# A change to a kernel

A Trainium2 kernel in raw Bass. Each change is traced through the code before it is run; then its result is given, and at the end why.

## The inputs

From the reference program:

~~~python
D_MODEL = 1024
BATCH = 1
SEQ = 256
DEPTH = 1
DEC_BATCH = 8
DEC_SEQ = 1
PAST_LEN = 2048
PAGE_SIZE = 128
SSD_HEADS = 16
SSD_HEADDIM = 64
SSD_D = SSD_HEADS * SSD_HEADDIM
SSD_GROUPS = 2
D_STATE = 128
CONV_W = 4
CONV_DIM = SSD_D + 2 * SSD_GROUPS * D_STATE
SSD_CHUNK = 64
HG_HEADS = 8
HG_DK = 128
HG_DV = 128
HG_D = HG_HEADS * HG_DV
HG_CHUNK = 32
D_MIX = SSD_D + HG_D
IN_SPLITS = (SSD_D, CONV_DIM, SSD_HEADS, HG_HEADS * HG_DK, HG_HEADS * HG_DK, HG_D, HG_D)
IN_COLS = sum(IN_SPLITS)
N_EGROUPS = 4
EXPERTS_PER_GROUP = 4
N_EXPERTS = N_EGROUPS * EXPERTS_PER_GROUP
EXPERT_FF = 512
TOP_K = 2
PLE_DIM = 256
EPS = 1e-6
kernel_name = 'hybrid_ssd_hgrn2_hmoe_decode_step'
~~~

The reference program's inputs, by name, type and shape:

~~~text
x_prompt: float32 [1, 256, 1024]
x_sample: float32 [8, 1, 1024]
state_ssm: float32 [1, 8, 16, 64, 128]
state_conv: float32 [1, 8, 3, 1536]
state_hgrn: float32 [1, 8, 8, 128, 128]
p_prompt: float32 [1, 1, 256, 256]
p_sample: float32 [1, 8, 1, 256]
norm_mix_w: float32 [1, 1024]
w_in: float32 [1, 1024, 6672]
conv_w: float32 [1, 4, 1536]
conv_b: float32 [1, 1536]
dt_bias: float32 [1, 16]
a_log: float32 [1, 16]
d_skip: float32 [1, 16]
ssd_norm_w: float32 [1, 1024]
lb_logits: float32 [2, 1024]
hg_norm_w: float32 [1, 1024]
w_out: float32 [1, 2048, 1024]
norm_ffn_w: float32 [1, 1024]
w_router_group: float32 [1, 1024, 4]
b_router_group: float32 [1, 4]
w_router_expert: float32 [1, 1024, 16]
b_router_expert: float32 [1, 4, 4]
w_exp_gate: float32 [1, 16, 1024, 512]
w_exp_up: float32 [1, 16, 1024, 512]
w_exp_down: float32 [1, 16, 512, 1024]
norm_ple_w: float32 [1, 1024]
w_ple_gate: float32 [1, 1024, 1024]
w_ple_proj: float32 [1, 256, 1024]
final_norm_w: float32 [1024]
~~~

## The kernel

This version passes the check below. Parts that the changes do not touch are left out, as marked.

~~~python
from contextlib import ExitStack
import concourse.bass as bass
import numpy as np
from concourse import mybir
ALU = mybir.AluOpType
ACT = mybir.ActivationFunctionType
AX = mybir.AxisListType
F32 = mybir.dt.float32
BF16 = mybir.dt.bfloat16
P = 128
D = 1024
NP_, NS = 256, 8
T = NP_ + NS
# ... lines 14 to 19 left out
HH, DK, DV = 8, 128, 128
# ... lines 21 to 32 left out
EPS = 1e-6
ARENA = 43400
TOK = [(0, 128), (128, 128), (256, 8)]
BIG = 1e30
C_Z, C_X, C_DT, C_Q = 0, SD, SD + CONV, SD + CONV + H
# ... lines 38 to 44 stand in the diff
LATE_ORDER = [k + 4 * half for k in range(4) for half in range(2)]
K_ID, K_CAUSAL, K_ONES, K_AFTER, K_LM, K_W4 = 0, 128, 256, 512, 640, 640 + 1024
K_IOTA = K_W4 + 4
K_TOK = K_IOTA + 384
K_EPS = K_TOK + 3
K_HALF = K_EPS + 1
K_N = K_HALF + 1
# ... lines 52 to 54 left out
def constants():
    i = np.arange(P)
    row, col = i[:, None], i[None, :]
    c = np.zeros((P, K_N), np.float32)
    c[:, K_ID:K_ID + P] = row == col
    c[:, K_CAUSAL:K_CAUSAL + P] = row <= col
# ... lines 61 to 70 stand in the diff
    c[:, K_EPS] = EPS
    c[:, K_HALF] = i >= CAP
    return np.concatenate([c, np.zeros((P, ZEROS), np.float32)], axis=1)
class JobList:
    def __init__(self):
        self.at = {}
    def add(self, *name):
        self.at[name] = len(self.at)
# ... lines 79 to 101 left out
def make_jobs():
# ... lines 103 to 120 left out
    for tt in range(2):
        for half in range(2):
# ... lines 123 to 131 left out
        a.add("st", i)
    for tt in range(2):
        for half in range(2):
            a.add("vtok", tt, half)
    for half in range(2):
# ... lines 137 to 144 stand in the diff
        if h == Y_NORM_AT:
            for g in range(G):
                a.add("yn", g)
        a.add("proj", P_Z + 2 * h)
        if h:
            for name in ("klt", "o", "sth"):
                a.add(name, h - 1)
        a.add("proj", P_Z + 2 * h + 1)
# ... lines 153 to 158 stand in the diff
        v.add("mix", c)
    a.add("norm", 1)
    v.add("rlog")
    v.add("rt")
    for tt in range(3):
        for half in range(2):
# ... lines 165 to 174 left out
    for tt in range(3):
        for half in range(2):
            (v if tt == 1 else a).add("out", tt, half)
    return a, v
def build(nc, ins, outs, consts):
    ja, jv = make_jobs()
# ... lines 181 to 183 left out
    bc_rows = dram("bc_rows", (NS, 2 * G * N))
    v_rows = dram("v_rows", (NS, HH * DV))
# ... lines 186 to 194 left out
    with ctx:
        def sb(name, shape):
            return ctx.enter_context(nc.sbuf_tensor(name, shape, F32))
        def sem(name):
            return ctx.enter_context(nc.semaphore(name))
        K = sb("K", [P, K_N])
        ident = K[:, K_ID:K_ID + P]
        ones = K[:, K_ONES:K_ONES + P]
        eps = K[:, K_EPS:K_EPS + 1]
# ... lines 204 to 210 left out
        def carve(*shape, at=None):
            if at is not None:
                used[0] = at
            n = int(np.prod(shape))
            v = arena[:, used[0]:used[0] + n]
            used[0] += n
            assert used[0] <= ARENA, used[0]
            if len(shape) == 1:
                return v
            names = "abcd"[:len(shape)]
            return v.rearrange(f"p ({' '.join(names)}) -> p {' '.join(names)}",
                               **{c: s for c, s in zip(names, shape)})
        PR = carve(NPROJ, T)
# ... lines 224 to 245 left out
        convu = carve(CT, NS, 3)
# ... lines 247 to 251 left out
        tail, bcs = rows_a[:, 0:CONV], rows_a[0:NS, CONV:CONV + 2 * G * N]
        EMq = [EM, rows_a[:, 0:4 * 384].rearrange("p (h l) -> p h l", h=4)]
        QK = [carve(2, 8, NP_, at=decode)]
        R = carve(2, NP_)
        L = carve(2, NP_)
# ... lines 257 to 265 stand in the diff
        stage_h = carve(HH, DV, at=early)
        vb = carve(2, HH * DV)
        assert used[0] <= early + CT * T
        vss = stage_h[0:NS, :, :].rearrange("p a b -> p (a b)")
        KK = sq
        ysq, osq, ms = PR[:, P_Z:P_Z + 8], PR[:, P_V:P_V + 8], PR[:, P_Q:P_Q + 8]
# ... lines 272 to 316 left out
        ple_in = ([K[:, K_AFTER + T * c:K_AFTER + T * (c + 1)] for c in range(4)] +
# ... lines 318 to 321 left out
        def small(*shape):
            n = int(np.prod(shape))
# ... lines 324 to 345 left out
        DX = small(NS, KT)
        EX = small(NS, KT)
        xds = small(NS, KT)
        yss = small(NS, KT)
# ... lines 350 to 365 left out
        dtx = sq[0:NS, 0:4, :].rearrange("p a b -> p (a b)")[:, 0:D]
        eax = sq[0:NS, 4:8, :].rearrange("p a b -> p (a b)")[:, 0:D]
        bank = [ctx.enter_context(nc.psum_tensor(f"bank{i}", [P, 512], F32)) for i in range(8)]
        a_full, a_took = sem("a_full"), sem("a_took")
        v_full, v_took = sem("v_full"), sem("v_took")
# ... lines 371 to 393 left out
        u1_ready, u1_used = sem("u1_ready"), sem("u1_used")
        store = sem("store")
        hg_sig, hg_fk = sem("hg_sig"), sem("hg_fk")
        drow_ready = sem("drow_ready")
# ... lines 398 to 404 stand in the diff
        u2_ready = sem("u2_ready")
        y_raw, gate_silu, sq_m, sd_m, mixed = (sem("y_raw"), sem("gate_silu"), sem("sq_m"), sem("sd_m"),
                                               sem("mixed"))
        r_in, r_exp = sem("r_in"), sem("r_exp")
# ... lines 409 to 424 left out
        def _(eng):
            eng.dma_start(K[:, :], consts[:, 0:K_N]).then_inc(ld_k, 16)
            for i, (t0, n) in enumerate(TOK):
# ... lines 428 to 432 left out
            for g, c in enumerate(starts):
# ... lines 434 to 437 left out
            def w_out_group(g):
                if g < 2:
                    eng.wait_ge(a_full, ja["proj", 4 * (11 + g) + 3] + 1)
                else:
                    eng.wait_ge(v_full, jv["mix", 2 * (g - 2) + 1] + 1)
# ... lines 443 to 446 left out
            def weights(m, t, ex, h, p, first):
                for k, (name, slot, full, used_by) in enumerate((
# ... lines 449 to 475 left out
            def ple_weights(done):
                eng.dma_start(ptok[:, 0:2], ins["p_prompt"][0, 0].rearrange("(t p) c -> p t c", p=P)).then_inc(done, 16)
                eng.dma_start(ptok[0:NS, 2], ins["p_sample"][0, :, 0]).then_inc(done, 16)
                eng.dma_start(wpp[:, :], w_pp).then_inc(done, 16)
            eng.wait_ge(v_full, jv["os", HH - 1] + 1)
            eng.wait_ge(a_took, ja["sth", HH - 1] + 1)
# ... lines 482 to 487 stand in the diff
            load_up(1)
            w_out_group(3)
            eng.wait_ge(mixed, KT + HH)
            load_down(1)
            eng.wait_ge(v_full, jv["mix", 5] + 1)
            load_up(2)
            eng.wait_ge(v_full, jv["mix", KT - 1] + 1)
# ... lines 495 to 499 left out
            def load_pairs():
# ... lines 501 to 503 left out
                for k in range(TOP_K):
                    r = pair_rows[k * T:(k + 1) * T]
                    eng.dma_start(pairs[:, 0:2, k], r[0:NP_].rearrange("(t p) d -> p t d", p=P)).then_inc(pair_in, 16)
                    eng.dma_start(pairs[0:NS, 2, k], r[NP_:T]).then_inc(pair_in, 16)
# ... lines 508 to 537 left out
            for tt, (t0, n) in enumerate(TOK):
                if tt == 1:
                    eng.wait_ge(v_took, jv["out", tt, 1] + 1)
# ... lines 541 to 546 left out
        def _(eng):
# ... lines 548 to 570 left out
            eng.wait_ge(v_took, jv["bcs"] + 1)
# ... lines 572 to 586 left out
            def s2_load(b):
                eng.dma_start(S2[:, b % 2], ins["state_hgrn"][0, b].rearrange("h k v -> k h v")).then_inc(s2_in[b % 2], 16)
            def s2_store(b):
                eng.wait_ge(s2_new, HH * (b + 1))
                eng.dma_start(outs[7][0, b].rearrange("h k v -> k h v"), S2[:, b % 2]).then_inc(s2_out[b % 2], 16)
            def vb_load(b):
                eng.dma_start(vb[:, b % 2], v_rows[b:b + 1].to_broadcast([P, HH * DV])).then_inc(vb_in[b % 2], 16)
# ... lines 594 to 608 left out
            for b in range(NS):
                s2_store(b)
                if b + 2 < NS:
                    vb_load(b + 2)
                    eng.wait_ge(v_full, jv["os", b] + 1)
# ... lines 614 to 624 left out
            eng.wait_ge(v_full, jv["mix", KT - 1] + 1)
# ... lines 626 to 676 left out
            eng.wait_ge(v_took, jv["idx"] + 1)
# ... lines 678 to 692 left out
        def _(eng):
            mm = nc.tensor.matmul
# ... lines 695 to 701 left out
            def open_v(*name):
                n = jv[name]
                if n >= 4:
                    eng.wait_ge(v_took, n - 3)
                return bank[4 + n % 4]
# ... lines 707 to 721 left out
            nc.tensor.transpose(open_v("prm")[:, 0:R_N], prow[0:R_N], ident[0:R_N, 0:R_N]).then_inc(v_full, 1)
# ... lines 723 to 740 left out
            nc.tensor.transpose(open_v("prmD")[:, 0:KT], drow[0:KT], ident[0:KT, 0:KT]).then_inc(v_full, 1)
# ... lines 742 to 745 left out
            last.then_inc(v_full, 1)
# ... lines 747 to 753 left out
            last.then_inc(v_full, 1)
# ... lines 755 to 759 left out
            last.then_inc(v_full, 1)
            for g in range(G):
                ps = open_v("cb", g)
                mm(ps[:, 0:NP_], CV[:, KT + g, 0:P], CV[:, KT + G + g, 0:NP_], start=True, stop=True)
                mm(ps[:, NP_:384], CV[:, KT + g, P:NP_], CV[:, KT + G + g, P:NP_], start=True, stop=True
                   ).then_inc(v_full, 1)
            eng.wait_ge(dtx_ready, 2)
            ps = open_v("dts")
            for k, src in enumerate((dtx, eax)):
                for f in range(KT):
                    c = (k * KT + f) * NS
                    last = nc.tensor.transpose(ps[:, c:c + NS], src[:, f * P:(f + 1) * P], ident[0:NS, 0:NS])
            last.then_inc(v_full, 1)
            ps = open_a("btok")
            for tt in range(2):
                for g in range(G):
                    last = nc.tensor.transpose(ps[:, (2 * tt + g) * P:(2 * tt + g + 1) * P],
                                               CV[:, KT + g, tt * P:(tt + 1) * P], ident)
# ... lines 778 to 780 left out
            after = K[:, K_AFTER:K_AFTER + P]
            mm(ps[:, 0:H], after, av[:, 0], start=True, stop=False)
            mm(ps[:, 0:H], ones, av[:, 1], start=False, stop=True)
            mm(ps[:, H:2 * H], after, av[:, 1], start=True, stop=True)
            mm(ps[:, 2 * H:3 * H], after, av[:, 0], start=True, stop=True).then_inc(a_full, 1)
            for i in range(3):
                ps = open_a("tail", i)
                for j in range(4):
                    last = nc.tensor.transpose(ps[0:11, j * P:(j + 1) * P], PR[:, 4 * i + j, NP_ - 3:T], ident)
                last.then_inc(a_full, 1)
            for tt in range(2):
                for half in range(2):
                    ps = open_v("xs", tt, half)
                    for j in range(4):
                        last = nc.tensor.transpose(ps[:, j * P:(j + 1) * P],
                                                   CV[:, 4 * half + j, tt * P:(tt + 1) * P], ident)
                    last.then_inc(v_full, 1)
# ... lines 798 to 804 left out
            def diff(q):
                heads = slice(4 * q, 4 * q + 4)
                eng.wait_ge(am_ready, 2)
                for part, (w, tile) in enumerate(((after, 0), (after, 1), (ones, 1))):
                    ps = open_a("diff", q, part)
                    mm(ps[:, :].rearrange("p (h l) -> p h l", h=4), w, AM[:, tile, heads], start=True, stop=True
                       ).then_inc(a_full, 1)
            def y_pair(f):
                ps = open_v("y", f)
                eng.wait_ge(m_ready, 2 * f + 2)
                pair = [(slice(HD * i, HD * i + HD), slice(HD * (2 * f + i), HD * (2 * f + i) + HD),
                         EMq[f // 2 % 2][:, (2 * f + i) % 4]) for i in range(2)]
                for r, c, m in pair:
                    mm(ps[r, 0:NP_], xdt[:, 0, c], m[:, 0:NP_], start=True, stop=False, skip_group_check=True)
                for r, c, m in pair:
                    last = mm(ps[r, P:NP_], xdt[:, 1, c], m[:, NP_:384], start=False, stop=True, skip_group_check=True)
                last.then_inc(v_full, 1)
# ... lines 822 to 827 left out
            for i in range(2):
                ps = open_a("st", i)
                for j in range(4):
                    f = 4 * i + j
                    for tt in range(2):
                        last = mm(ps[:, j * P:(j + 1) * P], xw[:, tt, f * P:(f + 1) * P],
                                  btok[:, tt, (f // 4) * N:(f // 4 + 1) * N], start=(tt == 0), stop=(tt == 1))
                last.then_inc(a_full, 1)
            for tt in range(2):
                for half in range(2):
                    ps = open_a("vtok", tt, half)
                    for j in range(4):
                        last = nc.tensor.transpose(ps[:, j * P:(j + 1) * P],
                                                   PR[:, P_V + 4 * half + j, tt * P:(tt + 1) * P], ident)
# ... lines 842 to 844 left out
            for half in range(2):
                ps = open_a("vs", half)
                for j in range(4):
                    last = nc.tensor.transpose(ps[0:NS, j * P:(j + 1) * P], PR[:, P_V + 4 * half + j, NP_:T], ident)
                last.then_inc(a_full, 1)
            def levels(h):
# ... lines 851 to 874 stand in the diff
                hc = slice(h * P, (h + 1) * P)
                ps = open_a("klt", h)
                eng.wait_ge(kl_ready, h // 2 + 1)
                for tt in range(2):
# ... lines 879 to 885 stand in the diff
                   ).then_inc(a_full, 1)
                ps = open_a("sth", h)
                eng.wait_ge(a_took, ja["klt", h] + 1)
                for tt in range(2):
                    last = mm(ps[:, 0:DV], klt[:, hl, tt], vtok[:, tt, hc], start=(tt == 0), stop=(tt == 1))
                last.then_inc(a_full, 1)
            for h in range(HH):
# ... lines 893 to 895 left out
                if h == Y_NORM_AT:
                    for g in range(G):
                        ps = open_a("yn", g)
                        eng.wait_ge(sq_m, 1)
                        for j in range(4):
                            last = mm(ps[:, 0:T], ones, ysq[:, 4 * g + j], start=(j == 0), stop=(j == 3))
# ... lines 902 to 913 left out
            def mix(c, ks):
                g = c // 2
                s = (13 + g) % 2
                if 0 in ks:
# ... lines 918 to 920 left out
                    ps = open_v("mix", c)
                ps = bank[4 + jv["mix", c] % 4]
                w = W[:, s].rearrange("p (k c) -> p k c", k=16)
                for k in ks:
                    if c == 0 and k >= KT:
                        eng.wait_ge(mixed, k + 1)
                    x = PR[:, k] if k < KT else PR[:, P_F + k - KT]
                    last = mm(ps[:, 0:T], w[:, k, (c % 2) * P:(c % 2) * P + P], x, start=(k == 0), stop=(k == 15))
# ... lines 929 to 934 stand in the diff
                eng.wait_ge(sq_m, 2 + h // 4)
                mm(ps[:, 0:T], ones, osq[:, h], start=True, stop=True).then_inc(a_full, 1)
            for c in range(2, 4):
                mix(c, range(KT))
            for c in range(4):
                mix(c, range(KT, 16))
            def router_part(k):
                ps = open_v("rlog") if k == 0 else bank[4 + jv["rlog"] % 4]
                eng.wait_ge(norm_done, KT + k + 1)
                last = mm(ps[0:20, 0:T], wr[:, k], hT[:, k], start=(k == 0), stop=(k == KT - 1))
                if k == KT - 1:
                    last.then_inc(v_full, 1)
            def turn_factors(ps, col):
                for i, (t0, n) in enumerate(TOK):
                    last = nc.tensor.transpose(ps[0:n, col + i:col + i + 1], rstd[0:1, 1, t0:t0 + n], ident[0:1, 0:1])
# ... lines 950 to 960 left out
            mm(ps[:, 0:T], ones, sq[:, 0], start=True, stop=True).then_inc(a_full, 1)
            def h_row(i, half):
                t0, n = TOK[i]
                ps = open_a("ht", i, half)
                for j in range(4):
                    last = nc.tensor.transpose(ps[0:n, j * P:(j + 1) * P], hT[:, 4 * half + j, t0:t0 + n], ident)
# ... lines 967 to 969 left out
            ps = open_v("rt")
            eng.wait_ge(v_took, jv["rlog"] + 1)
            for i, (t0, n) in enumerate(TOK):
                nc.tensor.transpose(ps[0:n, 20 * i:20 * i + 20], rstd[0:20, 0, t0:t0 + n], ident[0:20, 0:20])
            eng.wait_ge(a_took, ja["norm", 1] + 1)
            turn_factors(ps, 60).then_inc(v_full, 1)
# ... lines 976 to 978 left out
            def keep_busy(ps, times):
                for _ in range(times):
                    mm(ps[:, :], ident, K[:, 0:512], start=True, stop=True)
            eng.wait_ge(counting_ready, 1)
            eng.wait_ge(mt_ready, 2)
            ps = open_v("cnt")
            up_to, every = counting[:, 0:P], counting[:, P:2 * P]
            mm(ps[:, 0:4 * E], up_to, Mt[:, :, :], start=True, stop=False, skip_group_check=True)
            for i in range(3):
                last = mm(ps[:, E * (i + 1):4 * E].rearrange("p (t e) -> p t e", e=E), every,
                          Mt[:, i:i + 1].to_broadcast([P, 3 - i, E]), start=False, stop=(i == 2), skip_group_check=True)
            last.then_inc(v_full, 1)
            halves = [slice(CAP * c, CAP * c + CAP) for c in range(2)]
            ps = open_v("idx")
            eng.wait_ge(oh_ready, 1)
            for i in range(3):
                for c in range(3):
                    for r in halves:
                        last = mm(ps[r, 0:1], OH[:, 0, i], places[:, i, c:c + 1], start=(i == 0 and c == 0),
                                  stop=(i == 2 and c == 2))
            last.then_inc(v_full, 1)
            def table(name, first, turns):
                ps = open_v("tab", name)
                for t in range(first, turns):
                    eng.wait_ge(oh_ready, t + 1)
                    for i in range(3):
                        for r in halves:
                            last = mm(ps[r, RV * (t - first):RV * (t - first + 1)], OH[:, t, i], rv[:, i, t],
                                      start=(i == 0), stop=(i == 2))
                last.then_inc(v_full, 1)
            def over_table(ps):
                for t in range(2 * E):
                    eng.wait_ge(o_oh_ready, t + 1)
                    for i in range(3):
                        last = mm(ps[:, RV * t:RV * (t + 1)], o_OH[:, t % OH_SLOTS, i], rv[:, i, t % E], start=(i == 0), stop=(i == 2))
                    last.then_inc(o_oh_used if t < 2 * E - 1 else o_tab, 1)
            keep_busy(bank[4 + jv["tab", 0] % 4], 3)
            eng.wait_ge(rv_ready, 1)
            table(0, 0, TAB0)
            def gate(m, t, h, p, wait=True):
# ... lines 1019 to 1023 left out
                for k in range(KT):
                    last = mm(bank[p][:, :], o_xgT[:, p, k], wg[:, k], start=(k == 0), stop=(k == KT - 1))
# ... lines 1026 to 1114 left out
            def halves_act(t):
# ... lines 1116 to 1119 left out
                else:
                    eng.wait_ge(v_took, jv["tab", 1] + 1)
# ... lines 1122 to 1215 left out
            for c in range(KT):
# ... lines 1217 to 1222 left out
                last.then_inc(v_full, 1)
# ... lines 1224 to 1241 left out
            turn_factors(ps, 0).then_inc(v_full, 1)
            for half in range(2):
                out_row(open_v("out", 1, half), 1, half).then_inc(v_full, 1)
# ... lines 1245 to 1247 left out
        def _(eng):
            activation = nc.scalar.activation
            def full(*name):
                n = ja[name]
                eng.wait_ge(a_full, n + 1)
                return bank[n % 4]
# ... lines 1254 to 1277 left out
            def proj(n, func=ACT.Copy):
                activation(PR[:, n], full("proj", n)[:, 0:T], func).then_inc(a_took, 1)
# ... lines 1280 to 1293 left out
            activation(ea[0:NS], av[0:NS, 2], ACT.Exp).then_inc(ea_ready, 1)
            for n in range(P_Q, P_Q + 4):
# ... lines 1296 to 1301 left out
            def f_gates(h):
                ps = full("proj", P_F + h)[:, 0:T]
                activation(KK[:, h], ps, ACT.Sigmoid, scale=-1.0).then_inc(hg_sig, 1)
                activation(PR[:, P_F + h], ps, ACT.Sigmoid).then_inc(a_took, 1)
            eng.wait_ge(v_full, jv["dts"] + 1)
            for n in range(P_Q + 4, P_V + 4):
# ... lines 1308 to 1311 left out
                b = n - (P_Q + 5)
                if not 0 <= b < NS:
# ... lines 1314 to 1322 left out
            eng.wait_ge(s1_new, NS * KT)
# ... lines 1324 to 1326 left out
            for q in range(H // 4):
                if q == 1:
                    eng.wait_ge(tail_out, 32)
                if q >= 2:
                    eng.wait_ge(v_full, jv["y", 2 * (q - 2) + 1] + 1)
                em = EMq[q % 2]
                for part in range(3):
                    ps = full("diff", q, part)[:, :].rearrange("p (h l) -> p h l", h=4)
                    if part < 2:
                        activation(em[:, :, NP_ * part:NP_ * part + P], ps, ACT.Exp).then_inc(a_took, 1)
                    else:
                        for j in range(4):
                            last = activation(em[:, j, P:NP_], ps[:, j], ACT.Exp, bias=rest[:, 4 * q + j:4 * q + j + 1])
# ... lines 1340 to 1343 left out
            eng.wait_ge(v_full, jv["y", KT - 1] + 1)
# ... lines 1345 to 1349 left out
            eng.wait_ge(v_took, jv["y", KT - 1] + 1)
            for half in range(2):
                activation(vss[:, 512 * half:512 * half + 512], full("vs", half)[0:NS, :], ACT.Copy).then_inc(a_took, 1)
            def decode_kv(b):
                eng.wait_ge(vb_in[b % 2], 16 * (b // 2 + 1))
                for h in range(HH):
                    x = vb[:, b % 2, h * DV:(h + 1) * DV]
                    activation(x, x, ACT.Copy, scale=KK[:, h, NP_ + b:NP_ + b + 1]).then_inc(u2_ready, 1)
            def head_take(h):
                hl = h % 2
                if h == 0:
                    eng.wait_ge(st_out, 16)
                activation(klt[:, hl].rearrange("p a b -> p (a b)"), full("klt", h)[:, 0:NP_], ACT.Copy).then_inc(a_took, 1)
                activation(PR[:, P_F + h, 0:NP_], full("o", h)[:, 0:NP_], ACT.Copy).then_inc(a_took, 1)
                if h == 0:
                    eng.wait_ge(vs_out, 16)
                activation(stage_h[:, h], full("sth", h)[:, 0:DV], ACT.Copy).then_inc(a_took, 1)
            eng.wait_ge(hg_fk, 2 * HH)
            decode_kv(0)
            for h in range(HH):
                if h == Y_NORM_AT:
                    eng.wait_ge(y_raw, 1)
                    activation(ysq, PR[:, 0:KT], ACT.Square).then_inc(sq_m, 1)
# ... lines 1373 to 1377 left out
                proj(P_Z + 2 * h, ACT.Silu)
                if h:
                    head_take(h - 1)
                proj(P_Z + 2 * h + 1, ACT.Silu)
# ... lines 1382 to 1388 stand in the diff
            for h in range(HH):
                activation(ms[:, h], full("on", h)[:, 0:T], ACT.Ln, scale=1.0 / DV, bias=eps).then_inc(a_took, 1)
            eng.wait_ge(a_took, ja["on", HH - 1] + 1)
            for i in range(2):
                activation(ms[:, 4 * i:4 * i + 4], ms[:, 4 * i:4 * i + 4], ACT.Exp, scale=-0.5).then_inc(sd_m, 1)
            for c in range(KT):
                square(c, v_took, jv["mix", c] + 1)
# ... lines 1396 to 1445 left out
            for i, (t0, n) in enumerate(TOK):
# ... lines 1447 to 1472 left out
            for c in range(KT):
                eng.wait_ge(v_took, jv["pg", c] + 1)
# ... lines 1475 to 1481 left out
            eng.wait_ge(v_took, jv["sd"] + 1)
# ... lines 1483 to 1488 left out
        def _(eng):
# ... lines 1490 to 1494 left out
            def full(*name):
                n = jv[name]
                eng.wait_ge(v_full, n + 1)
                return bank[4 + n % 4]
            def took(*name):
                eng.wait_ge(v_took, jv[name] + 1)
            def tt(out, a, b, op=ALU.mult):
                return nc.vector.tensor_tensor(out, a, b, op)
# ... lines 1503 to 1508 left out
            def col(r):
# ... lines 1510 to 1513 left out
            def weighted(c, job, row):
                took(job, c)
                ts(hT[:, c], xT[:, c], col(row + c), ALU.mult).then_inc(norm_done, 1)
            def token_factors(k, ps):
                nc.vector.reciprocal(rtok[0:NS, k, 2:3], ps[0:NS, 2:3]).then_inc(rtok_ready, 1)
                return nc.vector.reciprocal(rtok[:, k, 0:2], ps[:, 0:2])
            def norm(k, row):
                eng.wait_ge(a_took, ja["norm", k] + 1)
                link(nc.vector.reciprocal(rstd[:, 0], rstd[:, 1]))
                for ft in range(KT):
                    stt(hT[:, ft], xT[:, ft], col(row + ft), rstd[:, 0], ALU.mult, ALU.mult).then_inc(norm_done, 1)
            nc.vector.tensor_copy(prm[:, 0:R_N], full("prm")[:, 0:R_N]).then_inc(v_took, 1)
# ... lines 1526 to 1534 left out
            nc.vector.tensor_copy(prm[:, R_N:R_N + KT], full("prmD")[:, 0:KT]).then_inc(v_took, 1)
            nc.vector.tensor_copy(convu.rearrange("p c b k -> p (c b k)"), full("cst")[:, 0:288]).then_inc(v_took, 1)
# ... lines 1537 to 1558 left out
            tt(dtr[0:NS, 2], ps[0:NS, 2 * H:3 * H], dtb[0:NS], ALU.add).then_inc(v_took, 1)
# ... lines 1560 to 1576 left out
            nc.vector.tensor_copy(dtx.rearrange("p (h q) -> p h q", q=HD), spread(dtv[0:NS, 2], HD)).then_inc(dtx_ready, 1)
            eng.wait_ge(ea_ready, 1)
            nc.vector.tensor_copy(eax.rearrange("p (h q) -> p h q", q=HD), spread(ea[0:NS], HD)).then_inc(dtx_ready, 1)
            causal = K[:, K_CAUSAL:K_CAUSAL + P].rearrange("p (o s) -> p o s", o=1).to_broadcast([P, H, P])
            nc.vector.tensor_copy(bcs, full("bcs")[0:NS, :]).then_inc(v_took, 1)
            for g in range(G):
                tt(CBm[:, g], full("cb", g)[:, 0:384], K[:, K_CAUSAL:K_CAUSAL + 384]).then_inc(v_took, 1)
            ps = full("dts")
            link(nc.vector.tensor_copy(DX, ps[:, 0:64].rearrange("p (f b) -> p b f", f=KT)))
            nc.vector.tensor_copy(EX, ps[:, 64:128].rearrange("p (f b) -> p b f", f=KT)).then_inc(v_took, 1)
            took("dts")
            tt(xds, CV[:, 0:KT, NP_:T].rearrange("p f b -> p b f"), DX).then_inc(xds_ready, 1)
            for i in range(2):
                for half in range(2):
                    tt(xdt[:, i, 512 * half:512 * half + 512].rearrange("p (h q) -> p h q", q=HD),
                       full("xs", i, half)[:, :].rearrange("p (h q) -> p h q", q=HD),
                       spread(dtv[:, i, 8 * half:8 * half + 8], HD)).then_inc(v_took, 1)
            for i in range(2):
                tt(AM[:, i], causal, spread(av[:, i], P)).then_inc(am_ready, 1)
            took("xs", 1, 1)
# ... lines 1597 to 1600 left out
            for b in range(NS):
# ... lines 1602 to 1613 left out
            eng.wait_ge(s1_new, NS * KT)
            link(tt(DX, CV[:, 0:KT, NP_:T].rearrange("p f b -> p b f"),
                    prm[:, R_N:R_N + KT].rearrange("p (o f) -> p o f", o=1).to_broadcast([P, NS, KT])))
            eng.wait_ge(a_took, ja["tail", 2] + 1)
            link(tt(PR[:, 0:KT, NP_:T].rearrange("p f b -> p b f"), yss, DX, ALU.add))
            def forget(h):
# ... lines 1620 to 1623 left out
                ts(KK[:, h], KK[:, h], oml[:, h:h + 1], ALU.mult).then_inc(hg_fk, 1)
                ts(PR[:, P_F + h], PR[:, P_F + h], oml[:, h:h + 1], ALU.mult, lb[:, h:h + 1], ALU.add).then_inc(hg_fk, 1)
# ... lines 1626 to 1628 left out
            def last_of(x, s):
                return x[:, :, :, s - 1:s].to_broadcast([P, 2, NP_ // (2 * s), s])
            def tree(pair, first=0, stop=8):
                h = slice(2 * pair, 2 * pair + 2)
                f2 = PR[:, P_F + 2 * pair:P_F + 2 * pair + 2, 0:NP_]
                q2 = PR[:, P_Q + 2 * pair:P_Q + 2 * pair + 2, 0:NP_]
                k2 = KK[:, h, 0:NP_]
                qk = QK[pair % 2]
                if pair >= 2 and first == 0:
                    eng.wait_ge(v_full, jv["off", 2 * pair - 3] + 1)
# ... lines 1639 to 1641 left out
                for a in range(first, stop):
# ... lines 1643 to 1647 left out
                    ol, orr = halves(qk[:, :, a], s)
# ... lines 1649 to 1670 left out
            def y_take(f):
                stt(PR[:, f, 0:NP_], CV[:, f, 0:NP_], col(R_N + f), full("y", f)[:, 0:NP_], ALU.mult, ALU.add
                    ).then_inc(v_took, 1)
# ... lines 1674 to 1676 left out
                tt(em, em, CBm[:, h // 8]).then_inc(m_ready, 1)
                if h % 2 and h >= 5:
                    y_take(h // 2 - 2)
            for f in range(KT - 2, KT):
                y_take(f)
# ... lines 1682 to 1711 stand in the diff
                    st = S2[:, h % 2, k]
                    stt(st, st, PR[:, P_F + k, NP_ + h:NP_ + h + 1], vb[:, h % 2, k * DV:(k + 1) * DV],
                        ALU.mult, ALU.add).then_inc(s2_new, 1)
                if h < HH - 2:
                    tree(h // 2 + 1, 4 * (h % 2), 4 * (h % 2) + 4)
                if h == Y_NORM_AT - 2:
                    eng.wait_ge(a_took, ja["proj", P_Z + KT - 1] + 1)
                    tt(y, y, PR[:, P_Z:P_Z + KT]).then_inc(y_raw, 1)
                if h == HH - 1:
                    eng.wait_ge(sd_m, 1)
# ... lines 1722 to 1728 stand in the diff
                    eng.wait_ge(a_took, ja["proj", P_G + KT - 1] + 1)
                last = stt(o[:, h], o[:, h], col(R_HN + h), PR[:, P_G + h], ALU.mult, ALU.mult)
            link(last)
            for h in range(HH):
# ... lines 1733 to 1738 left out
            nc.vector.tensor_copy(rv[:, :, :, 0], K[:, K_TOK:K_TOK + 1].rearrange("p (o c) -> p o c", o=1)
                                  .to_broadcast([P, 3, E]))
            for i, (t0, n) in enumerate(TOK):
# ... lines 1742 to 1744 left out
                ts(places[:, i, 0:1], K[:, K_TOK:K_TOK + 1], 2.0, ALU.mult)
            nc.vector.tensor_copy(counting, K[:, K_CAUSAL:K_CAUSAL + 2 * P]).then_inc(counting_ready, 1)
# ... lines 1747 to 1751 left out
            for c in range(KT):
                tt(xT[:, c], xT[:, c], full("mix", c)[:, 0:T], ALU.add).then_inc(v_took, 1)
# ... lines 1754 to 1761 left out
            def red(out, x, op):
                link(nc.vector.tensor_reduce(out, x, AX.X, op))
# ... lines 1764 to 1768 left out
            def top(out, x, op):
                return nc.vector.tensor_reduce(out, x, AX.X, op)
            def of_group(x):
                return x.rearrange("p t (g o) -> p t g o", o=1).to_broadcast([P, 3, EG, EPG])
            w4 = K[:, K_W4:K_W4 + 4].rearrange("p (o e) -> p o e", o=1).to_broadcast([P, 3, 4])
            link(nc.vector.memset(Mt[:, :, :], 0.0))
            nc.vector.tensor_copy(rstd[0:20, 0], full("rlog")[0:20, 0:T]).then_inc(v_took, 1)
# ... lines 1776 to 1779 left out
            ts(rt[0:NS, 2], ps[0:NS, 40:60], rtok[0:NS, 0, 2:3], ALU.mult).then_inc(v_took, 1)
            took("rt")
            w16 = K[:, K_W4:K_W4 + 4].rearrange("p (o g e) -> p o g e", o=1, g=1).to_broadcast([P, 3, EG, EPG])
# ... lines 1783 to 1806 left out
            tt(Mt[0:NS, 2].rearrange("p (g e) -> p g e", g=EG), first[0:NS, 2], second[0:NS, 2], ALU.add).then_inc(mt_ready, 1)
            def one_hots(start, stop):
                for t in range(start, stop):
                    tt(OH[:, t], K[:, K_IOTA:K_IOTA + CAP].rearrange("p (o s) -> p o s", o=1).to_broadcast([P, 3, CAP]),
# ... lines 1811 to 1815 left out
            nc.vector.tensor_reduce(most[:, :], ps[:, 3 * E:4 * E], AX.X, ALU.max).then_inc(v_took, 1)
            took("cnt")
            one_hots(1, TAB0)
            ts(first_at[:, :], full("idx")[:, 0:1], AWAY, ALU.add, K[:, K_HALF:K_HALF + 1], ALU.add).then_inc(v_took, 1)
# ... lines 1820 to 1870 left out
            tables(full("tab", 0), TAB0, 0).then_inc(v_took, 1)
# ... lines 1872 to 1921 left out
            def late_rows():
                at = late_at
                link(ts(at, tabf[:, SENT:E, 0], K[:, K_HALF:K_HALF + 1], ALU.subtract, 0.5, ALU.mult))
                ts(late_hot, K[:, K_IOTA:K_IOTA + T], -1.0, ALU.add, at[:, 0:1], ALU.is_equal).then_inc(late_ready, 1)
# ... lines 1926 to 1936 left out
            def weigh(n):
                eng.wait_ge(sum_took, 2 * KT + n + 1)
                ts(hT[:, n], xT[:, n], col(R_PLE + n), ALU.mult).then_inc(norm_done, 1)
            eng.wait_ge(tab_ready, 1)
            halves_mul(0)
            tables(full("tab", 1), E - TAB0, TAB0).then_inc(v_took, 1)
# ... lines 1943 to 1983 left out
            def gate_in(c):
                tt(gs[:, c % 2], full("pg", c)[:, 0:T], rstd[:, 0]).then_inc(v_took, 1)
            def add_ple(c):
# ... lines 1987 to 1990 left out
                ts(fT[:, c], xT[:, c], col(R_FIN + c), ALU.mult).then_inc(norm_done, 1)
# ... lines 1992 to 1996 left out
            token_factors(1, full("sd")).then_inc(v_took, 1)
            took("sd")
            for half in range(2):
                ts(ostage[:, 1, 512 * half:512 * half + 512], full("out", 1, half)[:, :], rtok[:, 1, 1:2], ALU.mult
                   ).then_inc(v_took, 1)
# ... lines 2002 to 2022 left out
~~~

## The check

Each version is built for the chip and then run in the instruction-level simulator with its race detector on. The run must end, and the outputs must be finite and agree with the reference within bounds. A version can fail by a data race, a semaphore race, a deadlock, NaN or inf, wrong values, a read of memory that it has not written, or a refusal by the build. The simulator fills memory that was never written with NaN and refuses most reads of bytes that still belong to an earlier tile. The race detector takes semaphore waits and drains, with what follows from them, as order. Queue order serves between TensorE's matmuls and transposes, except in the row-tile case below; on another engine it does not order a compute instruction's write after an earlier compute instruction's read, whatever the distance. It also counts as data races, when nothing orders them, two engines on one PSUM bank and 32-partition quadrant, reads included; two matmuls from different row tiles of one tiling mode into one bank and quadrant; and two Pool instructions in which different Q7 cores both read or both write the same 16 partitions, the cores being counted from each operand's start partition. A wait on an engine's compute instruction covers its earlier compute instructions. Most reads of SBUF or PSUM bytes last written under another tensor's name are refused, padding included.

## Change 1, to the kernel above

~~~diff
--- before.py
+++ after.py
@@ -38,7 +38,8 @@
 P_X, P_Q, P_F, P_V, P_Z, P_G = 0, 12, 20, 28, 36, 44
 NPROJ = 52
 Y_NORM_AT = 6
-LEVELS = 7
+BLK = P // 2
+NL = 7
 TAB0 = 4
 OH_SLOTS = 8
 RV = 8
@@ -61,10 +62,11 @@
     c[:, K_ONES:K_ONES + P] = 1.0
     c[:, K_ONES + P:K_ONES + 2 * P] = row <= col
     c[:, K_AFTER:K_AFTER + P] = row > col
-    for a in range(LEVELS):
-        x = row ^ col
-        c[:, K_LM + a * P:K_LM + (a + 1) * P] = (x >= 2 ** a) & (x < 2 ** (a + 1)) & (row < col)
-    c[:, K_LM + LEVELS * P:K_LM + (LEVELS + 1) * P] = row == col
+    r, q = row % BLK, np.arange(BLK)[None, :]
+    for a in range(NL - 1):
+        x = r ^ q
+        c[:, K_LM + a * BLK:K_LM + (a + 1) * BLK] = (x >= 2 ** a) & (x < 2 ** (a + 1)) & (r < q)
+    c[:, K_LM + (NL - 1) * BLK:K_LM + NL * BLK] = r == q
     c[:, K_W4:K_W4 + 4] = [4, 3, 2, 1]
     c[:, K_IOTA:K_IOTA + 3 * P] = np.arange(1, 3 * P + 1)
     c[:, K_TOK:K_TOK + 3] = row + P * np.arange(3)
@@ -137,8 +139,7 @@
         a.add("vs", half)
     for h in range(HH):
         for tt in range(2):
-            for b in range(2):
-                v.add("lv", h, tt, b)
+            v.add("lv", h, tt)
         v.add("off", h)
         if h:
             v.add("os", h - 1)
@@ -153,6 +154,7 @@
     for name in ("klt", "o", "sth"):
         a.add(name, HH - 1)
     v.add("os", HH - 1)
+    v.add("ot")
     for h in range(HH):
         a.add("on", h)
     for c in range(KT):
@@ -257,9 +259,11 @@
         S2 = carve(2, HH, DV, at=decode + 5120)
         assert used[0] <= ARENA
         QK.append(carve(2, 8, NP_, at=temp))
-        LVt = carve(2, 8, P)
+        LVt = carve(2, NL, BLK)
         AT = carve(2, 384)
         klt = carve(2, 2, P)
+        Qz = carve(HH, NS, NS)
+        orow = carve(2 * DV)
         assert used[0] <= decode
         KL = [carve(2, NP_, at=KT * T), carve(2, NP_)]
         assert used[0] <= P_Q * T
@@ -398,7 +402,8 @@
         mixers_done = sem("mixers_done")
         lb_exp, lb_in = sem("lb_exp"), sem("lb_in")
         qk_ready, kl_ready = sem("qk_ready"), sem("kl_ready")
-        at_ready = sem("at_ready")
+        lv_masked, at_sum, at_moved = sem("lv_masked"), sem("at_sum"), sem("at_moved")
+        qz_ready = sem("qz_ready")
         vs_out, vb_in = sem("vs_out"), [sem("vb_in0"), sem("vb_in1")]
         s2_in = [sem("s2_in0"), sem("s2_in1")]
         s2_new, s2_out = sem("s2_new"), [sem("s2_out0"), sem("s2_out1")]
@@ -482,6 +487,7 @@
             eng.wait_ge(mixers_done, 1)
             load_gate(0)
             load_up(0)
+            eng.wait_ge(v_full, jv["ot"] + 1)
             load_down(0)
             w_out_group(2)
             load_gate(1)
@@ -851,24 +857,34 @@
                 qk, hl = QK[h // 2 % 2], h % 2
                 eng.wait_ge(qk_ready, 16 * (h // 2 + 1))
                 for tt in range(2):
-                    tk = slice(tt * P, (tt + 1) * P)
-                    for b in range(2):
-                        ps = open_v("lv", h, tt, b)
-                        for j in range(4):
-                            a = 4 * b + j
-                            if a < LEVELS:
-                                x = y = qk[:, hl, a, tk]
-                            else:
-                                x, y = KK[:, h, tk], PR[:, P_Q + h, tk]
-                            last = mm(ps[:, j * P:(j + 1) * P], x, y, start=True, stop=True)
-                        last.then_inc(v_full, 1)
+                    ps = open_v("lv", h, tt)
+                    blocks = [slice(tt * P + BLK * i, tt * P + BLK * i + BLK) for i in range(2)]
+                    for a in range(NL):
+                        for i, tk in enumerate(blocks):
+                            x = qk[:, hl, a, tk] if a < NL - 1 else KK[:, h, tk]
+                            y = qk[:, hl, a, tk] if a < NL - 1 else PR[:, P_Q + h, tk]
+                            mm(ps[BLK * i:BLK * i + BLK, BLK * a:BLK * a + BLK], x, y, start=True, stop=True)
+                    mm(ps[0:BLK, BLK * NL:BLK * NL + BLK], qk[:, hl, NL - 1, blocks[0]], qk[:, hl, NL - 1, blocks[1]],
+                       start=True, stop=True).then_inc(v_full, 1)
                 ps = open_v("off", h)
                 mm(ps[:, 0:P], qk[:, hl, 7, 0:P], qk[:, hl, 7, P:NP_], start=True, stop=True).then_inc(v_full, 1)
             def decode_out(b):
                 ps = open_v("os", b)
+                eng.wait_ge(qz_ready, 2)
+                for half in range(2):
+                    eng.wait_ge(s2_new, HH * b + 4 * half + 4)
+                    for i in range(4):
+                        h = 4 * half + i
+                        last = mm(ps[32 * i:32 * i + NS, DV * half:DV * half + DV], Qz[:, h, b], S2[:, b % 2, h],
+                                  start=True, stop=True)
+                last.then_inc(v_full, 1)
+            def decode_turn():
+                ps = open_v("ot")
+                eng.wait_ge(v_took, jv["os", HH - 1] + 1)
                 for h in range(HH):
-                    eng.wait_ge(s2_new, HH * b + h + 1)
-                    last = mm(ps[:, h:h + 1], S2[:, b % 2, h], PR[:, P_Q + h, NP_ + b:NP_ + b + 1], start=True, stop=True)
+                    r = slice(32 * (h % 4), 32 * (h % 4) + NS)
+                    last = nc.tensor.transpose(ps[:, NS * h:NS * h + NS], orow[r, DV * (h // 4):DV * (h // 4) + DV],
+                                               ident[r, r])
                 last.then_inc(v_full, 1)
             def head_out(h):
                 hl = h % 2
@@ -879,7 +895,6 @@
                     last = nc.tensor.transpose(ps[:, tt * P:(tt + 1) * P], KL[h // 2 % 2][:, hl, tt * P:(tt + 1) * P], ident)
                 last.then_inc(a_full, 1)
                 ps = open_a("o", h)
-                eng.wait_ge(at_ready, 2 * (h + 1))
                 eng.wait_ge(v_took, jv["off", h] + 1)
                 mm(ps[:, 0:NP_], vtok[:, 0, hc], AT[:, hl, 0:NP_], start=True, stop=False, skip_group_check=True)
                 mm(ps[:, P:NP_], vtok[:, 1, hc], AT[:, hl, NP_:384], start=False, stop=True, skip_group_check=True
@@ -929,6 +944,8 @@
                 if 15 in ks:
                     last.then_inc(v_full, 1)
             for c in range(2):
+                if c:
+                    decode_turn()
                 mix(c, range(KT))
             for h in range(HH):
                 ps = open_a("on", h)
@@ -1382,7 +1399,7 @@
                 if h < HH - 1:
                     decode_kv(h + 1)
             head_take(HH - 1)
-            eng.wait_ge(v_took, jv["os", HH - 1] + 1)
+            eng.wait_ge(v_took, jv["ot"] + 1)
             eng.wait_ge(a_took, ja["sth", HH - 1] + 1)
             for i in range(2):
                 activation(osq[:, 4 * i:4 * i + 4], PR[:, P_F + 4 * i:P_F + 4 * i + 4], ACT.Square).then_inc(sq_m, 1)
@@ -1682,30 +1699,53 @@
             eng.wait_ge(a_full, ja["st", 1] + 1)
             eng.wait_ge(st_out, 16)
             eng.wait_ge(hg_fk, 2 * HH)
-            def mask(h, i, b):
-                r = 2 * h + i - 1
-                if b == 0 and r > 0:
-                    eng.wait_ge(at_ready, r)
-                tt(LVt[:, i, 4 * b:4 * b + 4].rearrange("p a b -> p (a b)"), full("lv", h, i, b)[:, :],
-                   K[:, K_LM + 512 * b:K_LM + 512 * b + 512]).then_inc(v_took, 1)
+            nc.vector.memset(AT[BLK:P, :, 0:BLK], 0.0)
+            nc.vector.memset(AT[BLK:P, :, NP_:NP_ + BLK], 0.0)
+            nc.vector.memset(Qz[:, :, :, :], 0.0).then_inc(qz_ready, 1)
+            eng.wait_ge(qz_ready, 1)
+            nc.vector.tensor_copy(Qz.rearrange("p h b c -> p h (b c)")[:, :, 0:NS * NS:NS + 1], PR[:, P_Q:P_Q + HH, NP_:T]
+                                  ).then_inc(qz_ready, 1)
+            def mask(h, i):
+                if h:
+                    eng.wait_ge(at_sum, 2 * h + i - 1)
+                tt(LVt[:, i].rearrange("p a b -> p (a b)"), full("lv", h, i)[:, 0:NL * BLK], K[:, K_LM:K_LM + NL * BLK]
+                   ).then_inc(lv_masked, 1)
+            def own_block(h, i):
+                return AT[:, h % 2, NP_ * i:NP_ * i + P]
             def level_sum(h, i):
-                took("lv", h, i, 1)
-                nc.vector.tensor_reduce(AT[:, h % 2, 256 * i:256 * i + P], LVt[:, i].rearrange("p a c -> p c a"),
-                                        AX.X, ALU.add).then_inc(at_ready, 1)
+                eng.wait_ge(lv_masked, 2 * h + i + 1)
+                nc.vector.tensor_reduce(own_block(h, i)[:, BLK:P], LVt[:, i].rearrange("p a c -> p c a"), AX.X, ALU.add
+                                        ).then_inc(at_sum, 1)
+            def first_block(h, i):
+                eng.wait_ge(at_sum, 2 * h + i + 1)
+                nc.vector.tensor_copy(own_block(h, i)[0:BLK, 0:BLK], own_block(h, i)[0:BLK, BLK:P]).then_inc(at_moved, 1)
+            def between(h, i):
+                eng.wait_ge(at_moved, 2 * h + i + 1)
+                nc.vector.tensor_copy(own_block(h, i)[0:BLK, BLK:P], full("lv", h, i)[0:BLK, NL * BLK:NL * BLK + BLK]
+                                      ).then_inc(v_took, 1)
+            def take_decoded(b):
+                ps = full("os", b)[:, 0:2 * DV]
+                if b:
+                    took("os", b - 1)
+                    tt(orow, orow, ps, ALU.add).then_inc(v_took, 1)
+                else:
+                    nc.vector.tensor_copy(orow, ps).then_inc(v_took, 1)
             y = PR[:, 0:KT]
             o = PR[:, P_F:P_F + HH]
             for h in range(HH):
-                mask(h, 0, 0)
-                mask(h, 0, 1)
-                mask(h, 1, 0)
+                for i in range(2):
+                    mask(h, i)
                 if h >= 2:
                     eng.wait_ge(a_full, ja["o", h - 2] + 1)
-                level_sum(h, 0)
-                mask(h, 1, 1)
+                for i in range(2):
+                    level_sum(h, i)
+                for i in range(2):
+                    first_block(h, i)
+                for i in range(2):
+                    between(h, i)
                 nc.vector.tensor_copy(AT[:, h % 2, P:2 * P], full("off", h)[:, 0:P]).then_inc(v_took, 1)
-                level_sum(h, 1)
                 if h:
-                    nc.vector.tensor_copy(o[:, :, NP_ + h - 1], full("os", h - 1)[:, 0:HH]).then_inc(v_took, 1)
+                    take_decoded(h - 1)
                 eng.wait_ge(s2_in[h % 2], 16 * (h // 2 + 1))
                 for k in range(HH):
                     eng.wait_ge(u2_ready, h * HH + k + 1)
@@ -1722,7 +1762,9 @@
                     eng.wait_ge(y_raw, 1)
                     for f in range(KT):
                         stt(y[:, f], y[:, f], col(R_SN + f), rstd[:, f // 4], ALU.mult, ALU.mult).then_inc(mixed, 1)
-            nc.vector.tensor_copy(o[:, :, T - 1], full("os", HH - 1)[:, 0:HH]).then_inc(v_took, 1)
+            take_decoded(HH - 1)
+            nc.vector.tensor_copy(o[:, :, NP_:T], full("ot")[:, 0:HH * NS].rearrange("p (h b) -> p h b", h=HH)
+                                  ).then_inc(v_took, 1)
             for h in range(HH):
                 if h % 4 == 0:
                     eng.wait_ge(sq_m, 2 + h // 4)
~~~

### Trace

1. Hunks in order.
- Constants: `LEVELS` becomes `BLK` = 64 and `NL` = 7.
- `K_LM` masks: six levels and a diagonal, each 64 columns wide, rows taken modulo 64.
- Jobs: one `lv` job per (h, tt) instead of two; a new v job `ot` after `("os", 7)`.
- Carves: `LVt` shrinks to 2×7×64; new `Qz` (512 elements) and `orow` (256).
- Semaphores: `at_ready` gives way to `lv_masked`, `at_sum`, `at_moved`, `qz_ready`.
- DMA queue: a new wait on `v_full` for `ot` before `load_down(0)`.
- `levels`: 64-token blocks into PSUM partitions 0:64 and 64:128, plus a cross block in columns 448:512.
- `decode_out`: `Qz` stationary, outputs at partitions 32i:32i+8; new `decode_turn` with eight transposes of `orow`.
- `head_out`: the `at_ready` wait is removed.
- `decode_turn()` is issued between `mix(0)` and `mix(1)`.
- ScalarE: the wait before the squares moves from `os` 7 to `ot`.
- VectorE: memsets of `AT` and `Qz`, new `mask`, `level_sum`, `first_block`, `between`, `take_decoded`, a new loop order, one copy from the `ot` bank.

2. Space and masks. `LVt` falls from 2048 to 896 elements; `Qz` and `orow` add 768; the region shrinks by 384. The masks take 448 of the 1024 columns reserved at `K_LM`. Both fit.

3. Job numbers and banks. With B = `jv["lv", 0, 0]`, head 0 has B, B+1 and off at B+2. Head h≥1 has lv at B+4h−1 and B+4h, off at B+4h+1, `os` h−1 at B+4h+2. For h=7 that is B+27 to B+30. Then `os` 7 = B+31, `ot` = B+32, `mix` 0 = B+33, `mix` 1 = B+34. Four consecutive jobs take four different banks. VectorE increments `v_took` in `between(h,0)`, `between(h,1)`, the off copy and `take_decoded(h-1)`, which is the job order, once each. `mask` reads the lv bank without `v_took`, but `between` follows it on the same engine and a wait on a compute instruction covers the engine's earlier compute instructions, so the bank is released after both reads.

4. Do the `levels` matmuls overwrite or mislabel anything? Every operand spans 128 partitions, so all are one row tile; the outputs use column tiles 0 and 64. Each matmul has `start=True, stop=True`, so cleared bits harm no open group. Columns 0:448 are written on all 128 partitions, columns 448:512 on 0:64 only. `mask` reads 0:448 and `between` reads `[0:BLK, 448:512]`, so only written bytes are read. Level 6 (distance bit 64) pairs keys of block 0 with queries of block 1, all 64×64 entries valid, so no mask is needed.

5. The `AT` assembly. `level_sum` writes columns 64:128 of the own block on all partitions: rows 64:128 hold block 1's diagonal part in place, rows 0:64 hold block 0's, which `first_block` moves to columns 0:64; `between` fills rows 0:64, columns 64:128; rows 64:128, columns 0:64 stay at the memset zero for both `hl`. Waits for h=0: `lv_masked` 1, 2; `at_sum` 1, 2; `at_moved` 1, 2. For h=3: `mask(3,0)` waits `at_sum` ≥ 6, which is `level_sum(2,1)`, later than the last reader `level_sum(2,0)`... 2·3+0−1 is 5, which is `level_sum(2,0)` itself, the last reader of `LVt[:,0]`; `mask(3,1)` waits 6. For h=7: 13 and 14, then 15 and 16. The reuse of `AT[:, h%2]` is held by `a_full ≥ ja["o", h-2]+1`. Each semaphore has one incrementing engine, so every count names one instruction.

6. The removed `at_ready` wait. `head_out` keeps `v_took ≥ jv["off", h]+1`. The off copy now follows both `between` calls, so it covers all `AT` writes and the memsets. That wait closes the question.

7. `decode_out`. `Qz[:, h, b]` is 128×8 with q in column b only (flat index 9b); the zero fill and the diagonal copy are ordered by `qz_ready` 1, and TensorE waits for 2. The result has row b nonzero, and the sum over b in `orow` gives all rows. `s2_new` waits are 4 and 8 for b=0, 60 and 64 for b=7. These are four column tiles of one row tile, which share a bank legally. `take_decoded` reads all 128 partitions, columns 0:256, though only 32 partitions are written by this job. The `os` b−1 job sits at B+4h+2, the bank of `("off", 0)` (B+2) and of earlier full-width jobs such as `xs`; `os` 7 at B+31 shares the bank of lv jobs. With `xs` filling four consecutive banks over 128×512, these bytes were written under the same bank name and hold finite stale values. Stale rows are never read by `decode_turn`. The chain `took("os", b-1)` orders the in-place adds.

8. `decode_turn` on TensorE. For h=0..7, `r` is 0:8, 32:40, 64:72, 96:104, then the same again. Each transpose reads `orow[r, ...]` and `ident[r, r]`, both starting at partition 32·(h%4), with 8 contraction rows. The Trainium skill, "TensorE: Matmul & The Clock Gate", states that the row of the tile position comes from where the operands start in SBUF, so these fall in row tiles 0, 32, 64 and 96 of the same 32-row mode. Each writes `ps[:, 8h:8h+8]`: all 128 partitions, all four quadrants, of the single bank of `ot`. Is anything between consecutive transposes? The only waits are `open_v("ot")` (`v_took` ≥ B+29) and `v_took ≥ jv["os", 7]+1`, both before the loop; only `last` increments. The Trainium skill, "PSUM — Partial Sum Buffer", states that different row tiles may not access one bank at once, that software must synchronise them, and that disjoint columns do not help. The transposes for h=0 (row tile 0) and h=1 (row tile 32) write the same bank and quadrants with queue order only, which the check does not accept across row tiles. This is a PSUM conflict on every schedule.

9. Deadlock around `ot`? TensorE runs `mix(0, range(KT))`, which opens B+33 and needs `v_took` ≥ B+30, then `decode_turn` needs B+32, given by `take_decoded(7)` once `v_full` ≥ B+32. `mix(0)` increments only when 15 is in `ks`, so `ot` raises `v_full` to B+33 in order. `mix(1)` needs `v_took` ≥ B+31; `mix(3)` at B+36 needs B+33, the `ot` copy. ScalarE waits for `ot` before `sq_m` 2; VectorE waits on `sq_m` only after the copy. `load_down(0)` and `w_out_group(2)` now follow `ot`; `mix(0)` uses group 0, loaded by lines that are left out, as is the increment of `mixers_done`. The printed lines form no cycle.

10. Weighing. Space, counts, the `AT` assembly and the removed wait close on quoted lines. The stale partitions read by `take_decoded` come earlier but lie in banks already written in full. The eight transposes of `decode_turn` come from four row tiles into one bank with no semaphore between them, which holds on every schedule. A build refusal of operands at partition 96 is less likely, since 0/32/64/96 are the named tile positions. The forecast is a data race, a PSUM bank conflict among the transposes in `decode_turn`.

Verdict before the run: it fails with a data race (chance of passing: 7 in 100).

### Result

The version failed with a data race.

~~~text
PsumBankConflict: PSUM bank conflict (core 0): PE WRITE(bank4) and the earlier PE WRITE(bank4) both use PSUM bank 4, partitions 0-31, and nothing orders them: the earlier instruction is PE instruction #1007 and engine PE is only synchronized with PE instructions through #998. PSUM collision: two Tensor Engine matmuls from different row tiles (stationary operands at SBUF partitions 0 and 32, tiling mode 32x128) write the same PSUM bank quadrant (partitions 0-127 and 0-127) without ordering. The PE array runs different row tiles of one tiling mode concurrently; on trn2 this is NRT error 1004 (PSUM_COLLISION) at 4 or more fp32 columns per matmul and silently wrong sums at 1-2 columns.
Prior Instruction I-2054 :  PE Matmult wait:S[v_took]>=52 out=[dt.float32@bank4_set:[[512, 128], [1, 8]]] in=[dt.float32@K_set:[[2057, 8], [1, 8]], dt.float32@arena_set+34820:[[43400, 8], [1, 128]]] start_tensor_calc=True stop_tensor_calc=True is_transpose=True tile_size=(32, 128) tile_position=(0, 0) 
Current Instruction I-2055 :  PE Matmult out=[dt.float32@bank4_set+8:[[512, 128], [1, 8]]] in=[dt.float32@K_set+65856:[[2057, 8], [1, 8]], dt.float32@arena_set+1423620:[[43400, 8], [1, 128]]] start_tensor_calc=True stop_tensor_calc=True is_transpose=True tile_size=(32, 128) tile_position=(32, 0) 
~~~

## Trying a fix

Step 8 of the trace found this fault: I-2054 and I-2055 are the h=0 and h=1 transposes of `decode_turn`, row tiles 0 and 32 in 32x128 mode, both writing bank4. Transposing each half of `orow` over all 128 partitions leaves one row tile.

~~~diff
--- before.py
+++ after.py
@@ -882,8 +882,6 @@
                 ps = open_v("ot")
                 eng.wait_ge(v_took, jv["os", HH - 1] + 1)
-                for h in range(HH):
-                    r = slice(32 * (h % 4), 32 * (h % 4) + NS)
-                    last = nc.tensor.transpose(ps[:, NS * h:NS * h + NS], orow[r, DV * (h // 4):DV * (h // 4) + DV],
-                                               ident[r, r])
+                for half in range(2):
+                    last = nc.tensor.transpose(ps[:, P * half:P * half + P], orow[:, DV * half:DV * half + DV], ident)
                 last.then_inc(v_full, 1)
             def head_out(h):
@@ -1764,5 +1762,5 @@
                         stt(y[:, f], y[:, f], col(R_SN + f), rstd[:, f // 4], ALU.mult, ALU.mult).then_inc(mixed, 1)
             take_decoded(HH - 1)
-            nc.vector.tensor_copy(o[:, :, NP_:T], full("ot")[:, 0:HH * NS].rearrange("p (h b) -> p h b", h=HH)
+            nc.vector.tensor_copy(o[:, :, NP_:T], full("ot")[:, 0:2 * P].rearrange("p (h b) -> p h b", h=HH)[:, :, 0:NS]
                                   ).then_inc(v_took, 1)
             for h in range(HH):
~~~

Two full-height transposes share one row tile, so queue order serves. Head h lands at columns 32h to 32h+7, where the new copy reads; the job still raises `v_full` and `v_took` once each. The spare rows of `orow` are now transposed too: they come from written banks and should be finite, and they land in columns that the new copy does not read. A non-finite stale value, or a later fault in left-out lines, is the remaining risk. Chance of passing: 85 in 100.

The patched version passed the check.

The pass confirms that two full-height transposes, both in one row tile, satisfy the check, and that the spare rows of `orow` did no harm in the simulator; the patched version was not run on a chip. The patch cures the fault without a new wait. It gives up transposing only the eight live rows per head: the `ot` job now writes 256 columns instead of 64. The two hunks were run only together.

## Why change 1 failed

The rule is in the message and in the Trainium skill, "PSUM — Partial Sum Buffer": different row tiles must not access one bank at once, and software must order them.

Before the change, `decode_out` contracted `S2[:, b % 2, h]` over all 128 partitions in one row tile, and VectorE copied its columns straight into `o`, so queue order was enough.

A chip would be harmed too: each failing transpose writes 8 fp32 columns, and the message gives error 1004 from 4 columns up.

The trace in hindsight. Step 8 decided it: row tiles, bank and missing wait are as the run reported them. Step 5 first wrote that `mask(3,0)` waits "`at_sum` ≥ 6"; the value is 2·3+0−1 = 5, corrected within the step. Step 9 rested on left-out lines for `mixers_done` and the group 0 load; the patched version keeps that order and ends. It also keeps `take_decoded` and transposes the stale rows besides, which settles the doubt of step 7 for the simulator. The failing version was built and ran up to the transposes, so the build accepted operands at partition 96, which closes the doubt of step 10.

To carry over. When a change adds matmuls or transposes whose SBUF operands start at different multiples of 32 partitions, list each one's row tile and output bank and quadrants; two row tiles of one tiling mode into one bank and quadrant need a semaphore wait or a drain between them, or separate banks or quadrants, or operands that share one row tile, even at disjoint columns.
